# A change to a kernel

A Trainium2 kernel in Tile for eight cores. Each change is traced through the code before it is run; then its result is given, and at the end why.

## The inputs

From the reference program:

~~~python
D_MODEL = 2048
BATCH = 1
SEQ = 256
DEPTH = 2
N_MIXERS = 4
DEEPNORM_ALPHA = (2.0 * DEPTH) ** 0.25
DEEPNORM_BETA = (8.0 * DEPTH) ** -0.25
LN_EPS = 1e-5
D_FF = 4 * D_MODEL
NEG_INF = -1e30
LRU_WIDTH = D_MODEL
LRU_BLOCKS = 8
LRU_BLOCK_W = LRU_WIDTH // LRU_BLOCKS
CONV_WIDTH = 4
LRU_C = 8.0
ATTN_HEAD_DIM = 128
ATTN_HEADS = D_MODEL // ATTN_HEAD_DIM
MOBA_BLOCK = 256
MOBA_TOPK = 3
MOBA_Q_CHUNK = 16
ROPE_THETA = 500000.0
ROPE_DIM = ATTN_HEAD_DIM // 4
RWKV_HEAD_DIM = 64
RWKV_HEADS = D_MODEL // RWKV_HEAD_DIM
RWKV_DECAY_LORA = 96
RWKV_AAA_LORA = 96
RWKV_GATE_LORA = 256
RWKV_LNX_EPS = 64e-5
POOL_WINDOWS = (2, 4, 8, 16)
POOL_GROUPS = len(POOL_WINDOWS)
POOL_GROUP_W = D_MODEL // POOL_GROUPS
kernel_name = "hybrid_rglru_moba_rwkv7_pool_deepnorm"
~~~

## The kernel

This version passes the check below.

~~~python
import numpy as np
import ml_dtypes
from contextlib import ExitStack
from concourse import mybir, bass
F32 = mybir.dt.float32
BF = mybir.dt.bfloat16
AF = mybir.ActivationFunctionType
OP = mybir.AluOpType
AX = mybir.AxisListType
M8 = ("core_a", "core_b", "hbm")
D = 2048
ALPHA = 4.0 ** 0.25
EPS = 1e-5
GR = [list(range(8))]
T = 256
NX = 30
def input_shard_spec():
    return {
        "x": (None, None, M8),
        "mlp_w1": (None, None, M8),
        "mlp_w2": (None, M8, None),
        "rg_conv_w": (None, None, M8),
        "rg_conv_b": (None, M8),
        "rg_gate_a_w": (None, M8, None, None),
        "rg_gate_a_b": (None, M8, None),
        "rg_gate_x_w": (None, M8, None, None),
        "rg_gate_x_b": (None, M8, None),
        "rg_lambda": (None, M8),
        "rg_w_out": (None, None, M8),
        "moba_w_out": (None, None, M8),
        "ln_g": (None, None, M8),
        "ln_b": (None, None, M8),
    }
def _consts():
    bf = np.zeros((128, 128 + 128 + 32), np.float32)
    bf[:, :128] = np.eye(128)
    i = np.arange(128)
    bf[:, 128:256] = np.where(i[None, :] <= i[:, None], 0.0, -1e30)
    for m in range(32):
        bf[(m + 16) % 32, 256 + m] = 1.0
    pos = np.arange(T, dtype=np.float32)
    inv = (np.float32(500000.0) ** (-np.arange(0, 32, 2, dtype=np.float32) / np.float32(32))).astype(np.float32)
    ang = (pos[:, None] * inv[None, :]).astype(np.float32)
    c, s = np.cos(ang).T, np.sin(ang).T
    f = np.zeros((32, 512), np.float32)
    f[:16, :T] = c
    f[16:, :T] = c
    f[:16, T:] = -s
    f[16:, T:] = s
    return bf.astype(ml_dtypes.bfloat16), f
def kernel(tc, ins, outs):
    nc = tc.nc
    ET = mybir.EngineType
    with tc.manual_schedule(engines={ET.PE, ET.Activation, ET.DVE, ET.Pool, ET.SP}):
        _body(tc, nc, ins, outs)
def _run(gen, hooks):
    for i, _ in enumerate(gen):
        for f in hooks.get(i, ()):
            f()
def _body(tc, nc, ins, outs):
    V, S, G, PE = nc.vector, nc.scalar, nc.gpsimd, nc.tensor
    out = outs[0]
    es = ExitStack()
    cpool = es.enter_context(tc.sbuf_pool(name="cst", bufs=1))
    wpool = es.enter_context(tc.sbuf_pool(name="wts", bufs=8))
    wk = es.enter_context(tc.sbuf_pool(name="wk", bufs=2))
    est = ExitStack()
    erl = est.enter_context(tc.sbuf_pool(name="erl", bufs=1))
    acc = es.enter_context(tc.psum_pool(name="acc", bufs=4))
    tps = es.enter_context(tc.psum_pool(name="tps", bufs=1))
    H = (0, 1)
    def e1(shape, dt, name):
        return erl.tile(shape, dt, name=name)
    def t1(shape, dt, name):
        return cpool.tile(shape, dt, name=name)
    def tpt(shape, dt=BF):
        return tps.tile(shape, dt, name="tp", bufs=2)
    def stt(shape, dt=F32):
        return tps.tile(shape, dt, name="st", bufs=1)
    def acct(shape, dt=F32):
        return acc.tile(shape, dt, name="acc")
    bfc, fc = _consts()
    bfc_d = nc.inline_tensor(bfc, name="bfc")
    fc_d = nc.inline_tensor(fc, name="fc")
    RX = {}
    for l in range(2):
        for h in range(2):
            RX["y", l, h] = t1([128, 8, 2, 128], BF, f"yall{l}{h}")
            RX["yr", l, h] = t1([128, 8, 256], BF, f"yr{l}{h}")
            for s_ in range(2):
                RX["z", l, s_, h] = t1([128, 8, 2, 130], BF, f"zall{l}{s_}{h}")
                RX["st", l, s_, h] = t1([8, 256], F32, f"st8{l}{s_}{h}")
    RX["gb"] = t1([2, 8, 256], BF, "gbrow")
    cc = es.enter_context(tc.collective(replica_groups=GR, shared_outs=[v[:] for v in RX.values()], sems=NX))
    nx = [0]
    def xch(dst, src, pattern, kind, acq=None):
        sem = cc.sems[nx[0]]
        nx[0] += 1
        inc = cc.remote_dma_broadcast_einops(dst, src, remote_sem=sem, **{kind: pattern})
        cc.wait_inc(sem, inc, acquire=[dst if acq is None else acq])
    DEP = mybir.DependencyInfo(mybir.DependencyClass.Sync, mybir.DependencyReason.DATA)
    hist = []
    KD = 3
    def wload(dst, src, after=None):
        i = nc.sync.dma_start(out=dst, in_=src)
        if after is not None:
            tc.add_manual_dep(i.ins, after.ins.name, DEP, reason="pace")
        if len(hist) >= KD:
            tc.add_manual_dep(i.ins, hist[-KD].ins.name, DEP, reason="pace")
        hist.append(i)
    xo_in = e1([128, 2, 256], BF, "xo_in")
    nc.sync.dma_start(out=xo_in[:], in_=ins["x"][0].rearrange("(h p) c -> p h c", p=128))
    cb = t1([128, 288], BF, "cb")
    nc.scalar.dma_start(out=cb[:], in_=bfc_d[:, :])
    ident = cb[:, 0:128]
    maskneg = cb[:, 128:256]
    rot = cb[:, 256:288]
    prm = e1([16, 128], BF, "prm")
    row = 0
    ptab = {}
    def flat(name):
        ap = ins[name]
        return ap[tuple([slice(None)] * len(ap.shape))].flatten()
    for name, n in (("rg_conv_w", 8), ("rg_lambda", 2), ("rg_conv_b", 2), ("rg_gate_a_b", 2), ("rg_gate_x_b", 2)):
        (nc.scalar if n == 8 else G).dma_start(out=prm[row:row + n, :], in_=flat(name).rearrange("(r p) -> r p", p=128))
        ptab[name] = row
        row += n
    S.preload_act_table_set("natural_log_exp_and_others")
    pid = nc.sync.partition_id()
    win = ins["rg_w_in"][0].rearrange("(k p) c -> p k c", p=128)
    wu = wpool.tile([128, 16, 256], BF, name="w")
    def wu_load(j):
        wload(wu[:, 4 * j:4 * j + 4, :], win[:, 4 * j:4 * j + 4, bass.ds(pid * 256 + 2048, 256)])
    wu_load(0)
    wu_load(1)
    jw = t1([128, 512], BF, "jw")
    V.memset(jw[:], 0.0)
    ones = t1([128, 1], BF, "ones")
    V.memset(ones[:], 1.0)
    ones8 = t1([8, 128], F32, "ones8")
    V.memset(ones8[:], 1.0)
    cst = t1([128, 2], F32, "cstc")
    V.memset(cst[:, 0:1], 1e-18)
    V.memset(cst[:, 1:2], float(np.log(0.5)))
    us = e1([128, 2, T + 4], BF, "us")
    V.memset(us[:, :, 0:4], 0.0)
    junk = tps.tile([128, 512], F32, name="junk", bufs=1)
    def warm(n):
        for _ in range(n):
            PE.matmul(junk[:], jw[:, 0:128], jw[:], start=True, stop=True)
    xT = [RX["yr", 1, h] for h in H]
    xTo = [e1([128, 256], BF, f"xTo{h}") for h in H]
    xtp = []
    warm(4)
    for h in H:
        tp = tpt([128, 256])
        for kk in range(2):
            PE.transpose(tp[:, kk * 128:(kk + 1) * 128], xo_in[:, h, kk * 128:(kk + 1) * 128], ident)
        V.tensor_copy(xTo[h][:], tp[:])
        xch(xT[h][:], xTo[h][:], "R p f -> S p R f", "repeat")
        xtp.append(tp)
    xtrig = cc.last_trigger
    xo = t1([128, 2, T], F32, "xo")
    for h in H:
        V.tensor_scalar(xo[:, :, h * 128:(h + 1) * 128], xtp[h][:].rearrange("p (a t) -> p a t", a=2), ALPHA, None, OP.mult)
    prm2 = e1([16, 128], BF, "prm2")
    G.dma_start(out=prm2[0:8, :], in_=flat("ln_g").rearrange("(r p) -> r p", p=128))
    G.dma_start(out=prm2[8:16, :], in_=flat("ln_b").rearrange("(r p) -> r p", p=128))
    gbs = e1([2, 256], BF, "gbs")
    G.dma_start(out=gbs[0:1, :], in_=ins["ln_g"][1, 1:2, :])
    G.dma_start(out=gbs[1:2, :], in_=ins["ln_b"][1, 1:2, :])
    wga = e1([128, 2, 256], BF, "wga")
    wgx = e1([128, 2, 256], BF, "wgx")
    wu_load(2)
    wu_load(3)
    wload(wga[:], ins["rg_gate_a_w"][0, 0].rearrange("(k p) c -> p k c", p=128), after=xtrig)
    wload(wgx[:], ins["rg_gate_x_w"][0, 0].rearrange("(k p) c -> p k c", p=128))
    wg = wpool.tile([128, 16, 256], BF, name="w")
    for j in range(4):
        wload(wg[:, 4 * j:4 * j + 4, :], win[:, 4 * j:4 * j + 4, bass.ds(pid * 256, 256)])
    def load_wo(ap):
        w = wpool.tile([128, 16, 256], BF, name="w")
        r = ap.rearrange("(k p) c -> p k c", p=128)
        for j in range(4):
            wload(w[:, 4 * j:4 * j + 4, :], r[:, 4 * j:4 * j + 4, :])
        return w
    def load_w1(l, chunks=range(4), after=None):
        r = ins["mlp_w1"][l].rearrange("(k p) c -> p k c", p=128)
        ws = []
        for j in chunks:
            w = wpool.tile([128, 16, 256], BF, name="w")
            for i in range(4):
                wload(w[:, 4 * i:4 * i + 4, :], r[:, 4 * i:4 * i + 4, 256 * j:256 * j + 256], after=after)
                after = None
            ws.append(w)
        return ws
    def load_w2(l):
        r = ins["mlp_w2"][l].rearrange("(k p) c -> p k c", p=128)
        ws = []
        for j in range(4):
            w = wpool.tile([128, 8, 512], BF, name="w")
            for i in range(4):
                wload(w[:, 2 * i:2 * i + 2, :], r[:, 2 * i:2 * i + 2, 512 * j:512 * j + 512])
            ws.append(w)
        return ws
    def load_qkv():
        r = ins["moba_w_qkv"][0].rearrange("(k p) c -> p k c", p=128)
        ws = []
        for j in range(3):
            w = wpool.tile([128, 16, 256], BF, name="w")
            for i in range(4):
                wload(w[:, 4 * i:4 * i + 4, :], r[:, 4 * i:4 * i + 4, bass.ds(pid * 256 + 2048 * j, 256)])
            ws.append(w)
        return ws
    wo0 = load_wo(ins["rg_w_out"][0])
    fcs = t1([32, 512], F32, "fcs")
    nc.sync.dma_start(out=fcs[:], in_=fc_d[:, :])
    w1_0 = load_w1(0, range(0, 2))
    pp = stt([128, 16], BF)
    pr_ = e1([128, 16], F32, "pr_")
    lt = e1([128, 12], F32, "lt")
    chalf = e1([128, 2], F32, "chalf")
    diag = e1([128, 8, 128], BF, "diag")
    cw = ptab["rg_conv_w"]
    def rg_params():
        PE.transpose(pp[:], prm[:], ident[0:16, 0:16])
        V.tensor_copy(pr_[:], pp[:])
        lam = pr_[:, ptab["rg_lambda"]:ptab["rg_lambda"] + 2]
        V.tensor_scalar(lt[:, 0:2], lam, -1.0, 0.0, OP.mult, OP.max)
        V.tensor_scalar(lt[:, 2:4], lam, -1.0, None, OP.mult)
        V.tensor_tensor(lt[:, 2:4], lt[:, 2:4], lam, OP.min)
        S.activation(lt[:, 4:6], lt[:, 2:4], AF.Exp)
        S.activation(lt[:, 6:8], lt[:, 4:6], AF.Ln, bias=1.0)
        S.preload_act_table_set("exp_and_others")
        for i in range(8):
            V.tensor_scalar(diag[:, i, :], ident, pr_[:, cw + i:cw + i + 1], None, OP.mult)
        V.tensor_tensor(lt[:, 8:10], lt[:, 0:2], lt[:, 6:8], OP.add)
        V.tensor_scalar(chalf[:], lt[:, 8:10], -4.0, None, OP.mult)
    pp2 = stt([128, 16], BF)
    pc = t1([128, 16], F32, "pc")
    pca = t1([128, 16], F32, "pca")
    pgg = t1([128, 12], F32, "pgg")
    pay = {}
    gxo = t1([128, 2, T], F32, "gxo")
    def ln_params():
        PE.transpose(pp2[:], prm2[:], ident[0:16, 0:16])
        V.tensor_copy(pc[:], pp2[:])
        V.tensor_scalar(pca[:], pc[:], ALPHA, None, OP.mult)
        V.tensor_tensor(pgg[:, 0:6], pca[:, 0:6], pc[:, 2:8], OP.mult)
        V.tensor_tensor(pgg[:, 6:12], pca[:, 8:14], pc[:, 2:8], OP.mult)
        xch(RX["gb"][:], gbs[:], "R p f -> S p R f", "repeat")
        for kk in range(2):
            G.tensor_scalar(gxo[:, kk, :], xo[:, kk, :], pc[:, kk:kk + 1], None, OP.mult)
        for l in range(2):
            for s_ in range(2):
                o = (l * 2 + s_) * 2
                for h in H:
                    p = t1([128, 2, 130], BF, f"pay{l}{s_}{h}")
                    G.tensor_copy(p[:, :, 128:129], pc[:, o:o + 2].unsqueeze(2))
                    G.tensor_copy(p[:, :, 129:130], pc[:, 8 + o:10 + o].unsqueeze(2))
                    pay[l, s_, h] = p
    def et(name, dt=F32):
        return [e1([128, 2, 128], dt, f"{name}{h}") for h in H]
    uc, ub, tt = et("uc"), et("ub", BF), [e1([128, 4, 128], F32, f"tt{h}") for h in H]
    a_, th, a2, bx, hh, sq, gl, la = (et(n) for n in ("a_", "th", "a2", "bx", "hh", "sq", "gl", "la"))
    up, gp = [None, None], [None, None]
    def rowsel(r):
        return ident[0:16, r:r + 1].broadcast_to((16, 128))
    def inproj(dst, w, h):
        P = acct([128, 2, 128])
        dst[h] = P
        for m in range(2):
            for k in range(16):
                PE.matmul(P[:, m, :], w[:, k, m * 128:(m + 1) * 128], xT[h][:, k // 2, (k % 2) * 128:(k % 2 + 1) * 128], start=(k == 0), stop=(k == 15))
                if k % 8 == 7:
                    yield
    def conv(h):
        P = acct([128, 2, 128])
        for m in range(2):
            for j in range(4):
                PE.matmul(P[:, m, :], diag[:, 2 * j + m, :], us[:, m, 1 + j + 128 * h:129 + j + 128 * h], start=(j == 0), stop=False)
            PE.matmul(P[:, m, :], prm[:], rowsel(ptab["rg_conv_b"] + m), start=False, stop=True)
        S.copy(ub[h][:], P[:])
        V.tensor_copy(uc[h][:], P[:])
    def gates(h):
        P = acct([128, 4, 128])
        for g, w in enumerate((wga, wgx)):
            for m in range(2):
                d = P[:, 2 * g + m, :]
                for k in range(2):
                    PE.matmul(d, w[:, k, m * 128:(m + 1) * 128], ub[h][:, k, :], start=(k == 0), stop=False)
                PE.matmul(d, prm[:], rowsel(ptab["rg_gate_a_b"] + 2 * g + m), start=False, stop=True)
        S.activation(tt[h][:], P[:], AF.Tanh, scale=0.5)
        for m in range(2):
            V.tensor_scalar(la[h][:, m, :], tt[h][:, m, :], chalf[:, m:m + 1], chalf[:, m:m + 1], OP.mult, OP.add)
        S.activation(a_[h][:], la[h][:], AF.Exp)
        S.activation(th[h][:], la[h][:], AF.Tanh, scale=-1.0)
        V.scalar_tensor_tensor(bx[h][:], tt[h][:, 2:4, :], 1.0, uc[h][:], OP.add, OP.mult)
    def lru_a(h):
        V.tensor_tensor(a2[h][:], a_[h][:], a_[h][:], OP.mult)
        V.scalar_tensor_tensor(th[h][:], a2[h][:], 1.0, th[h][:], OP.add, OP.mult)
    def lru_b(h):
        S.activation(th[h][:], th[h][:], AF.Ln, bias=cst[:, 0:1])
        S.activation(th[h][:], th[h][:], AF.Exp, scale=0.5, bias=cst[:, 1:2])
        V.tensor_tensor(bx[h][:], bx[h][:], th[h][:], OP.mult)
        for m in range(2):
            init = 0.0 if h == 0 else hh[0][:, m, 127:128]
            V.tensor_tensor_scan(hh[h][:, m, :], a_[h][:, m, :], bx[h][:, m, :], init, OP.mult, OP.add)
    K2 = 0.7978845608028654
    def gelu_a(h):
        S.activation(sq[h][:], gp[h][:], AF.Square)
        V.tensor_scalar(sq[h][:], sq[h][:], -2 * 0.044715 * K2, -2 * K2, OP.mult, OP.add)
        V.tensor_tensor(sq[h][:], sq[h][:], gp[h][:], OP.mult)
        V.tensor_scalar(sq[h][:], sq[h][:], 80.0, None, OP.min)
    def gelu_b(h):
        S.activation(sq[h][:], sq[h][:], AF.Exp)
        S.activation(sq[h][:], sq[h][:], AF.Ln, bias=1.0)
        S.activation(sq[h][:], sq[h][:], AF.Exp, scale=-1.0)
        V.tensor_tensor(gl[h][:], sq[h][:], gp[h][:], OP.mult)
    yb = [wk.tile([128, 2, 128], BF, name="yb") for _ in H]
    def y_send(h):
        V.tensor_tensor(yb[h][:], gl[h][:], hh[h][:], OP.mult)
        xch(RX["y", 0, h][:], yb[h][:], "R p k t -> S p R k t", "repeat")
    warm(9)
    _run(inproj(up, wu, 0), {0: [rg_params]})
    S.copy(us[:, :, 4:132], up[0][:])
    _run(inproj(up, wu, 1), {0: [lambda: conv(0)], 1: [lambda: gates(0)]})
    V.tensor_copy(us[:, :, 132:260], up[1][:])
    lru_a(0)
    _run(inproj(gp, wg, 0), {0: [lambda: conv(1)], 1: [lambda: gates(1)]})
    gelu_a(0)
    S.preload_act_table_set("natural_log_exp_and_others")
    lru_a(1)
    _run(inproj(gp, wg, 1), {0: [ln_params]})
    warm(22)
    lru_b(0)
    gelu_b(0)
    y_send(0)
    gelu_a(1)
    lru_b(1)
    gelu_b(1)
    y_send(1)
    est.close()
    lt_ = es.enter_context(tc.sbuf_pool(name="late", bufs=2, reuse_waits="tile"))
    def lng(l, s, kk):
        c = (l * 2 + s) * 2 + kk
        return pc[:, c:c + 1]
    zt = {}
    stb = {}
    xab = {}
    def send_z(Pw, Pm, gres, res, l, s, h):
        p = pay[l, s, h]
        for m in range(2):
            V.scalar_tensor_tensor(p[:, m, 0:128], Pm(m), lng(l, s, m), gres[:, m, :], OP.mult, OP.add)
        xch(RX["z", l, s, h][:], p[:], "R p k f -> S p R k f", "repeat")
        z = wk.tile([128, 2, 128], F32, name="z", bufs=4)
        zt[l, s, h] = z
        zz = wk.tile([128, 2, 2, 128], BF, name="zz")
        V.tensor_tensor(z[:], Pw, res[:], OP.add)
        S.copy(zz[:, :, 0, :], z[:])
        S.activation(zz[:, :, 1, :], z[:], AF.Square)
        return zz
    def send_st(zz, l, s, h):
        sp = stt([1, 256])
        for kk in range(2):
            PE.matmul(sp[:], ones[:], zz[:, kk].rearrange("p a t -> p (a t)"), start=(kk == 0), stop=(kk == 1))
        sr = wk.tile([1, 256], F32, name="sr")
        S.copy(sr[:], sp[:])
        xch(RX["st", l, s, h][:], sr[:], "R p f -> S (R p) f", "repeat")
    def stats(l, s, h):
        tp_ = stt([128, 2, 128])
        PE.matmul(tp_[:].rearrange("p a t -> p (a t)"), ones8[:], RX["st", l, s, h][:], start=True, stop=True)
        nm = wk.tile([128, 128], F32, name="nm")
        rs = wk.tile([128, 128], F32, name="rs")
        m2 = wk.tile([128, 128], F32, name="m2")
        V.tensor_scalar(nm[:], tp_[:, 0, :], -1.0 / D, None, OP.mult)
        V.tensor_tensor(m2[:], nm[:], nm[:], OP.mult)
        V.scalar_tensor_tensor(rs[:], tp_[:, 1, :], 1.0 / D, m2[:], OP.mult, OP.subtract)
        V.tensor_scalar(rs[:], rs[:], 0.0, EPS, OP.max, OP.add)
        S.activation(rs[:], rs[:], AF.Ln)
        S.activation(rs[:], rs[:], AF.Exp, scale=-0.5)
        stb[l, s, h] = (nm, rs)
    def own_norm(l, s, h):
        z = zt[l, s, h]
        nm, rs = stb[l, s, h]
        xa = wk.tile([128, 2, 128], F32, name="xa", bufs=3)
        ga = wk.tile([128, 2, 128], F32, name="ga", bufs=3)
        G.tensor_tensor(z[:], z[:], nm[:].unsqueeze(1).broadcast_to((128, 2, 128)), OP.add)
        G.tensor_tensor(z[:], z[:], rs[:].unsqueeze(1).broadcast_to((128, 2, 128)), OP.mult)
        o = (l * 2 + s) * 2
        for kk in range(2):
            c = o + kk
            G.tensor_scalar(xa[:, kk, :], z[:, kk, :], pca[:, c:c + 1], pca[:, 8 + c:9 + c], OP.mult, OP.add)
            G.tensor_scalar(ga[:, kk, :], z[:, kk, :], pgg[:, c:c + 1], pgg[:, 6 + c:7 + c], OP.mult, OP.add)
        xab[l, s, h] = (xa, ga)
    def fold(P, nm, rs):
        gb = wk.tile([128, 2], F32, name="gb", bufs=4)
        S.copy(gb[:], P[:, 128:130])
        t = wk.tile([128, 128], F32, name="ft", bufs=3)
        V.scalar_tensor_tensor(t[:], nm[:], gb[:, 0:1], P[:, 0:128], OP.mult, OP.add)
        V.tensor_tensor(t[:], t[:], rs[:], OP.mult)
        return t, gb[:, 1:2]
    def out_proj(wo, yall, box):
        P = acct([128, 2, 128])
        box.append(P)
        for m in range(2):
            for k in range(16):
                PE.matmul(P[:, m, :], wo[:, k, m * 128:(m + 1) * 128], yall[:, k // 2, k % 2, :], start=(k == 0), stop=(k == 15))
            yield
    hTs, yrs = {}, {}
    def mlp1(ws, l, order):
        for h in H:
            hTs[l, h] = lt_.tile([128, 8, 128], BF, name="hT")
        pf, pa = [], []
        def drain(keep):
            while pf and (l, 0, pf[0][1]) in stb:
                P, h, m = pf.pop(0)
                t, b = fold(P, *stb[l, 0, h])
                pa.append((t, b, h, m))
            while len(pa) > keep:
                t, b, h, m = pa.pop(0)
                r = wk.tile([128, 128], F32, name="fr", bufs=3)
                S.activation(r[:], t[:], AF.Relu, bias=b)
                S.activation(hTs[l, h][:, m, :], r[:], AF.Square)
        for h, m in order:
            za = RX["z", l, 0, h]
            P = acct([128, 130])
            for k in range(16):
                PE.matmul(P[:], ws[m // 2][:, k, (m % 2) * 128:(m % 2 + 1) * 128], za[:, k // 2, k % 2, :], start=(k == 0), stop=(k == 15))
            pf.append((P, h, m))
            yield
            drain(1)
        drain(0)
    def mlp2(ws, l, h):
        hT = hTs[l, h]
        yp = lt_.tile([128, 16, 128], BF, name="yp")
        for g in range(4):
            P = acct([128, 4, 128])
            for i in range(4):
                m = 4 * g + i
                for k in range(8):
                    PE.matmul(P[:, i, :], ws[g][:, k, i * 128:(i + 1) * 128], hT[:, k, :], start=(k == 0), stop=(k == 7))
            if g % 2 == 0:
                V.tensor_copy(yp[:, 4 * g:4 * g + 4, :], P[:])
            else:
                S.copy(yp[:, 4 * g:4 * g + 4, :], P[:])
            if g == 3:
                xch(RX["yr", l, h][:], yp[:].rearrange("p (s m) t -> p s (m t)", s=8), "R p S f -> S p R f", "rearrange")
            yield
    zzb = {}
    def sum_send(l, h):
        yr = RX["yr", l, h]
        P = acct([128, 256])
        for r in range(8):
            PE.matmul(P[:], ident, yr[:, r, :], start=(r == 0), stop=(r == 7))
        xa, ga = xab[l, 0, h]
        zzb[l, 1, h] = send_z(P[:].rearrange("p (a t) -> p a t", a=2), lambda m: P[:, m * 128:(m + 1) * 128], ga, xa, l, 1, h)
    def proj_send(wo, l, h, mid=None):
        box = []
        _run(out_proj(wo, RX["y", l, h], box), {0: [mid] if mid else []})
        P = box[0]
        if l == 0:
            sl = slice(h * 128, (h + 1) * 128)
            ga, xa = gxo[:, :, sl], xo[:, :, sl]
        else:
            xa, ga = xab[0, 1, h]
            xa, ga = xa[:], ga[:]
        zzb[l, 0, h] = send_z(P[:], lambda m: P[:, m, :], ga, xa, l, 0, h)
    def st_send(l, s, h):
        send_st(zzb[l, s, h], l, s, h)
    proj_send(wo0, 0, 0)
    proj_send(wo0, 0, 1, lambda: st_send(0, 0, 0))
    w1_0 += load_w1(0, range(2, 4), after=cc.last_trigger)
    w2_0 = load_w2(0)
    wqkv = load_qkv()
    wo1 = load_wo(ins["moba_w_out"][0])
    w1_1 = load_w1(1)
    w2_1 = load_w2(1)
    A = [(0, m) for m in range(8)]
    B = [(1, m) for m in range(8)]
    _run(mlp1(w1_0, 0, A[0:4] + B[0:2] + A[4:6] + B[2:4] + A[6:8] + B[4:8]), {
        0: [lambda: st_send(0, 0, 1)],
        1: [lambda: stats(0, 0, 0)],
        4: [lambda: stats(0, 0, 1)],
        6: [lambda: own_norm(0, 0, 0)],
        9: [lambda: own_norm(0, 0, 1)]})
    _run(mlp2(w2_0, 0, 0), {})
    _run(mlp2(w2_0, 0, 1), {1: [lambda: sum_send(0, 0)], 2: [lambda: st_send(0, 1, 0)]})
    qk = lt_.tile([128, 4, T], BF, name="qk", bufs=1)
    vT = lt_.tile([128, 2, T], BF, name="vT", bufs=1)
    vv = lt_.tile([128, 2, 2, 128], BF, name="vv", bufs=1)
    SC = 128 ** -0.5
    def qkv(h, lag=0):
        pend, ap = [], []
        sl = slice(h * 128, (h + 1) * 128)
        za = RX["z", 0, 1, h]
        def act(dst, t, b):
            S.activation(dst, t[:], AF.Identity, bias=b)
        for j in range(6):
            P = acct([128, 130])
            w = wqkv[j // 2]
            m = j % 2
            for k in range(16):
                PE.matmul(P[:], w[:, k, m * 128:(m + 1) * 128], za[:, k // 2, k % 2, :], start=(k == 0), stop=(k == 15))
            yield
            pend.append((P, qk[:, j, sl] if j < 4 else vT[:, j - 4, sl]))
            while pend and (j >= lag):
                P, dst = pend.pop(0)
                t, b = fold(P, *stb[0, 1, h])
                ap.append((dst, t, b))
            while len(ap) > 1:
                act(*ap.pop(0))
        act(*ap.pop(0))
        yield
    def rope(h):
        sl = slice(h * 128, (h + 1) * 128)
        rp_ = stt([32, 4, 128])
        for j in range(4):
            PE.matmul(rp_[:, j, :], rot, qk[:, j, sl], start=True, stop=True)
        r1 = lt_.tile([32, 4, 128], F32, name="r1", bufs=1)
        r2 = lt_.tile([32, 4, 128], F32, name="r2", bufs=1)
        cosb = fcs[:, h * 128:(h + 1) * 128].unsqueeze(1).broadcast_to((32, 4, 128))
        sinb = fcs[:, T + h * 128:T + (h + 1) * 128].unsqueeze(1).broadcast_to((32, 4, 128))
        G.tensor_tensor(r1[:], qk[0:32, :, sl], cosb, OP.mult)
        V.tensor_tensor(r2[:], rp_[:], sinb, OP.mult)
        V.tensor_tensor(qk[0:32, :, sl], r1[:], r2[:], OP.add)
    def vtok(h):
        sl = slice(h * 128, (h + 1) * 128)
        tp = tpt([128, 2, 128])
        for i in range(2):
            PE.transpose(tp[:, i, :], vT[:, i, sl], ident)
        S.copy(vv[:, h], tp[:])
    pbs = {}
    def scores(h):
        sl = slice(h * 128, (h + 1) * 128)
        nk = (h + 1) * 128
        Sp = acct([128, 2, 256])
        for hd in range(2):
            for kb in range(h + 1):
                dst = Sp[:, hd, kb * 128:(kb + 1) * 128]
                last = kb == h
                PE.matmul(dst, qk[:, hd, sl], qk[:, 2 + hd, kb * 128:(kb + 1) * 128], start=True, stop=not last)
                if last:
                    PE.matmul(dst, ident, maskneg, start=False, stop=True)
        mx = lt_.tile([128, 2], F32, name="mx")
        V.tensor_reduce(mx[:], Sp[:, :, 0:nk], AX.X, OP.max)
        V.tensor_scalar(mx[:], mx[:], -SC, None, OP.mult)
        pr = lt_.tile([128, 2, 256], BF, name="pr", bufs=1)
        sm = lt_.tile([128, 2], F32, name="sm")
        for hd in range(2):
            S.activation(pr[:, hd, 0:nk], Sp[:, hd, 0:nk], AF.Exp, bias=mx[:, hd:hd + 1], scale=SC, accum_out=sm[:, hd:hd + 1])
        V.reciprocal(sm[:], sm[:])
        pb = lt_.tile([128, 2, 256], BF, name="pb", bufs=1)
        for hd in range(2):
            V.tensor_scalar(pb[:, hd, 0:nk], pr[:, hd, 0:nk], sm[:, hd:hd + 1], None, OP.mult)
        pbs[h] = pb
    pTs = {}
    def ptr(h):
        pb = pbs[h]
        pT = lt_.tile([128, 2, 2, 128], BF, name="pT")
        tp = tpt([128, 2, 2, 128])
        for hd in range(2):
            for kb in range(h + 1):
                PE.transpose(tp[:, hd, kb, :], pb[:, hd, kb * 128:(kb + 1) * 128], ident)
        V.tensor_copy(pT[:, :, 0:h + 1, :], tp[:, :, 0:h + 1, :])
        pTs[h] = pT
    def pv(h):
        pT = pTs[h]
        O = acct([128, 2, 128])
        for hd in range(2):
            for kb in range(h + 1):
                PE.matmul(O[:, hd, :], vv[:, kb, hd, :], pT[:, hd, kb, :], start=(kb == 0), stop=(kb == h))
        ob = wk.tile([128, 2, 128], BF, name="yb")
        S.copy(ob[:], O[:])
        xch(RX["y", 1, h][:], ob[:], "R p k t -> S p R k t", "repeat")
    _run(qkv(0), {0: [lambda: stats(0, 1, 0)], 2: [lambda: sum_send(0, 1)], 3: [lambda: st_send(0, 1, 1)], 5: [lambda: rope(0)]})
    own_norm(0, 1, 0)
    _run(qkv(1, 1), {0: [lambda: vtok(0), lambda: scores(0)], 1: [lambda: stats(0, 1, 1)], 2: [lambda: ptr(0)], 3: [lambda: pv(0)], 5: [lambda: rope(1)]})
    own_norm(0, 1, 1)
    scores(1)
    vtok(1)
    proj_send(wo1, 1, 0)
    ptr(1)
    st_send(1, 0, 0)
    pv(1)
    def outB():
        proj_send(wo1, 1, 1)
    _run(mlp1(w1_1, 1, A[0:5] + B[0:2] + A[5:8] + B[2:8]), {
        0: [lambda: stats(1, 0, 0), outB],
        2: [lambda: st_send(1, 0, 1)],
        5: [lambda: stats(1, 0, 1)],
        6: [lambda: own_norm(1, 0, 0)],
        9: [lambda: own_norm(1, 0, 1)]})
    _run(mlp2(w2_1, 1, 0), {})
    fcol = {}
    def fin_stats(h):
        st8 = RX["st", 1, 1, h]
        tp_ = stt([128, 2])
        for i in range(2):
            PE.matmul(tp_[:, i:i + 1], st8[:, i * 128:(i + 1) * 128], ones8[:, 0:1], start=True, stop=True)
        c = wk.tile([128, 6], F32, name="fc")
        cbf = wk.tile([128, 2], BF, name="fcb")
        V.tensor_scalar(c[:, 0:1], tp_[:, 0:1], -1.0 / D, None, OP.mult)
        V.tensor_tensor(c[:, 1:2], c[:, 0:1], c[:, 0:1], OP.mult)
        V.scalar_tensor_tensor(c[:, 2:3], tp_[:, 1:2], 1.0 / D, c[:, 1:2], OP.mult, OP.subtract)
        V.tensor_scalar(c[:, 2:3], c[:, 2:3], 0.0, EPS, OP.max, OP.add)
        S.activation(c[:, 3:4], c[:, 2:3], AF.Ln)
        S.activation(c[:, 4:5], c[:, 3:4], AF.Exp, scale=-0.5)
        S.activation(cbf[:, 1:2], c[:, 3:4], AF.Exp, scale=0.5)
        V.tensor_copy(cbf[:, 0:1], c[:, 0:1])
        tr = stt([2, 128], BF)
        PE.transpose(tr[:], cbf[:], ident)
        r = wk.tile([2, 128], BF, name="fr2")
        V.tensor_copy(r[:], tr[:])
        fcol[h] = (c[:, 4:5], r)
    def fin(h):
        za = RX["z", 1, 1, h]
        Ps = []
        for g in range(4):
            P = acct([128, 4, 128])
            for i in range(4):
                k = 4 * g + i
                PE.matmul(P[:, i, :], za[:, k // 2, k % 2, 0:128], ident, start=(i == 0), stop=False)
            Ps.append(P)
        fin_stats(h)
        rstd, r = fcol[h]
        ot = lt_.tile([128, 4, 512], BF, name="ot")
        gb = RX["gb"][:].rearrange("p r f -> p (r f)")
        for g in range(4):
            P = Ps[g]
            PE.matmul(P[:].rearrange("p a t -> p (a t)"), r[:], gb[:, g * 512:(g + 1) * 512], start=False, stop=True)
            if g % 2 == 0:
                V.tensor_scalar(ot[:, g, :], P[:].rearrange("p a t -> p (a t)"), rstd, None, OP.mult)
            else:
                S.activation(ot[:, g, :], P[:].rearrange("p a t -> p (a t)"), AF.Copy, scale=rstd)
            if g % 2 == 1:
                nc.sync.dma_start(out=out[0, h * 128:(h + 1) * 128, (g - 1) * 512:(g + 1) * 512], in_=ot[:, g - 1:g + 1, :].rearrange("p a f -> p (a f)"))
    _run(mlp2(w2_1, 1, 1), {1: [lambda: sum_send(1, 0)], 2: [lambda: st_send(1, 1, 0)]})
    fin(0)
    sum_send(1, 1)
    st_send(1, 1, 1)
    fin(1)
    es.close()
~~~

## The check

Each version is built for the chip and then run in the instruction-level simulator with its race detector on. The run must end, and the outputs must be finite and agree with the reference within bounds. A version can fail by a data race, a semaphore race, a deadlock, NaN or inf, wrong values, a read of memory that it has not written, or a refusal by the build. The simulator fills memory that was never written with NaN and refuses most reads of bytes that still belong to an earlier tile. Tile gives a tile its slot at its first write; tiles of one tag take their slots in the order in which the code first writes them, while other ready work may be reordered; a deadlock over slots is found when the kernel is built.

## Change 1, to the kernel above

~~~diff
--- before.py
+++ after.py
@@ -88,9 +88,12 @@
             RX["y", l, h] = t1([128, 8, 2, 128], BF, f"yall{l}{h}")
             RX["yr", l, h] = t1([128, 8, 256], BF, f"yr{l}{h}")
             for s_ in range(2):
+                if (l, s_) == (1, 1):
+                    RX["st", l, s_, h] = t1([128, 8, 6], F32, f"st8{l}{s_}{h}")
+                    RX["fin", h] = t1([128, 8, 256], BF, f"fin{h}")
+                    continue
                 RX["z", l, s_, h] = t1([128, 8, 2, 130], BF, f"zall{l}{s_}{h}")
                 RX["st", l, s_, h] = t1([8, 256], F32, f"st8{l}{s_}{h}")
-    RX["gb"] = t1([2, 8, 256], BF, "gbrow")
     cc = es.enter_context(tc.collective(replica_groups=GR, shared_outs=[v[:] for v in RX.values()], sems=NX))
     nx = [0]
     def xch(dst, src, pattern, kind, acq=None):
@@ -105,8 +108,8 @@
         i = nc.sync.dma_start(out=dst, in_=src)
         if after is not None:
             tc.add_manual_dep(i.ins, after.ins.name, DEP, reason="pace")
-        if len(hist) >= KD:
-            tc.add_manual_dep(i.ins, hist[-KD].ins.name, DEP, reason="pace")
+        if len(hist) >= KD + 1:
+            tc.add_manual_dep(i.ins, hist[-(KD if len(hist) > 4 else KD + 1)].ins.name, DEP, reason="pace")
         hist.append(i)
     xo_in = e1([128, 2, 256], BF, "xo_in")
     nc.sync.dma_start(out=xo_in[:], in_=ins["x"][0].rearrange("(h p) c -> p h c", p=128))
@@ -115,7 +118,8 @@
     ident = cb[:, 0:128]
     maskneg = cb[:, 128:256]
     rot = cb[:, 256:288]
-    prm = e1([16, 128], BF, "prm")
+    prm = e1([128, 128], BF, "prm")
+    V.memset(prm[:], 0.0)
     row = 0
     ptab = {}
     def flat(name):
@@ -131,10 +135,11 @@
     wu = wpool.tile([128, 16, 256], BF, name="w")
     def wu_load(j):
         wload(wu[:, 4 * j:4 * j + 4, :], win[:, 4 * j:4 * j + 4, bass.ds(pid * 256 + 2048, 256)])
-    wu_load(0)
-    wu_load(1)
+    for j in range(4):
+        wu_load(j)
     jw = t1([128, 512], BF, "jw")
     V.memset(jw[:], 0.0)
+    identf = t1([128, 128], F32, "identf")
     ones = t1([128, 1], BF, "ones")
     V.memset(ones[:], 1.0)
     ones8 = t1([8, 128], F32, "ones8")
@@ -171,8 +176,6 @@
     G.dma_start(out=gbs[1:2, :], in_=ins["ln_b"][1, 1:2, :])
     wga = e1([128, 2, 256], BF, "wga")
     wgx = e1([128, 2, 256], BF, "wgx")
-    wu_load(2)
-    wu_load(3)
     wload(wga[:], ins["rg_gate_a_w"][0, 0].rearrange("(k p) c -> p k c", p=128), after=xtrig)
     wload(wgx[:], ins["rg_gate_x_w"][0, 0].rearrange("(k p) c -> p k c", p=128))
     wg = wpool.tile([128, 16, 256], BF, name="w")
@@ -216,15 +219,16 @@
     fcs = t1([32, 512], F32, "fcs")
     nc.sync.dma_start(out=fcs[:], in_=fc_d[:, :])
     w1_0 = load_w1(0, range(0, 2))
-    pp = stt([128, 16], BF)
+    pp = stt([128, 128], BF)
     pr_ = e1([128, 16], F32, "pr_")
     lt = e1([128, 12], F32, "lt")
     chalf = e1([128, 2], F32, "chalf")
     diag = e1([128, 8, 128], BF, "diag")
     cw = ptab["rg_conv_w"]
     def rg_params():
-        PE.transpose(pp[:], prm[:], ident[0:16, 0:16])
-        V.tensor_copy(pr_[:], pp[:])
+        PE.transpose(pp[:], prm[:], ident)
+        V.tensor_copy(pr_[:], pp[:, 0:16])
+        V.tensor_copy(identf[:], ident)
         lam = pr_[:, ptab["rg_lambda"]:ptab["rg_lambda"] + 2]
         V.tensor_scalar(lt[:, 0:2], lam, -1.0, 0.0, OP.mult, OP.max)
         V.tensor_scalar(lt[:, 2:4], lam, -1.0, None, OP.mult)
@@ -239,33 +243,34 @@
     pp2 = stt([128, 16], BF)
     pc = t1([128, 16], F32, "pc")
     pca = t1([128, 16], F32, "pca")
-    pgg = t1([128, 12], F32, "pgg")
     pay = {}
-    gxo = t1([128, 2, T], F32, "gxo")
+    grow = t1([128, 2, 256], F32, "grow")
+    sel = e1([2, 2, 128], BF, "sel")
     def ln_params():
         PE.transpose(pp2[:], prm2[:], ident[0:16, 0:16])
         V.tensor_copy(pc[:], pp2[:])
         V.tensor_scalar(pca[:], pc[:], ALPHA, None, OP.mult)
-        V.tensor_tensor(pgg[:, 0:6], pca[:, 0:6], pc[:, 2:8], OP.mult)
-        V.tensor_tensor(pgg[:, 6:12], pca[:, 8:14], pc[:, 2:8], OP.mult)
-        xch(RX["gb"][:], gbs[:], "R p f -> S p R f", "repeat")
-        for kk in range(2):
-            G.tensor_scalar(gxo[:, kk, :], xo[:, kk, :], pc[:, kk:kk + 1], None, OP.mult)
-        for l in range(2):
-            for s_ in range(2):
-                o = (l * 2 + s_) * 2
-                for h in H:
-                    p = t1([128, 2, 130], BF, f"pay{l}{s_}{h}")
-                    G.tensor_copy(p[:, :, 128:129], pc[:, o:o + 2].unsqueeze(2))
-                    G.tensor_copy(p[:, :, 129:130], pc[:, 8 + o:10 + o].unsqueeze(2))
-                    pay[l, s_, h] = p
+        for l, s_ in ((0, 0), (0, 1), (1, 0)):
+            o = (l * 2 + s_) * 2
+            for h in H:
+                p = t1([128, 2, 130], BF, f"pay{l}{s_}{h}")
+                G.tensor_copy(p[:, :, 128:129], pc[:, o:o + 2].unsqueeze(2))
+                G.tensor_copy(p[:, :, 129:130], pc[:, 8 + o:10 + o].unsqueeze(2))
+                pay[l, s_, h] = p
+    def last_rows():
+        for i in range(2):
+            V.tensor_copy(sel[:, i, :], ident[0:2, i:i + 1].broadcast_to((2, 128)))
+        P = acct([128, 2, 256])
+        for i in range(2):
+            PE.matmul(P[:, i, :], sel[:, i, :], gbs[:], start=True, stop=True)
+        V.tensor_copy(grow[:], P[:])
     def et(name, dt=F32):
         return [e1([128, 2, 128], dt, f"{name}{h}") for h in H]
     uc, ub, tt = et("uc"), et("ub", BF), [e1([128, 4, 128], F32, f"tt{h}") for h in H]
     a_, th, a2, bx, hh, sq, gl, la = (et(n) for n in ("a_", "th", "a2", "bx", "hh", "sq", "gl", "la"))
     up, gp = [None, None], [None, None]
     def rowsel(r):
-        return ident[0:16, r:r + 1].broadcast_to((16, 128))
+        return ident[:, r:r + 1].broadcast_to((128, 128))
     def inproj(dst, w, h):
         P = acct([128, 2, 128])
         dst[h] = P
@@ -274,13 +279,13 @@
                 PE.matmul(P[:, m, :], w[:, k, m * 128:(m + 1) * 128], xT[h][:, k // 2, (k % 2) * 128:(k % 2 + 1) * 128], start=(k == 0), stop=(k == 15))
                 if k % 8 == 7:
                     yield
-    def conv(h):
+    def conv(h, e1_=None, e2_=None):
         P = acct([128, 2, 128])
         for m in range(2):
             for j in range(4):
                 PE.matmul(P[:, m, :], diag[:, 2 * j + m, :], us[:, m, 1 + j + 128 * h:129 + j + 128 * h], start=(j == 0), stop=False)
             PE.matmul(P[:, m, :], prm[:], rowsel(ptab["rg_conv_b"] + m), start=False, stop=True)
-        S.copy(ub[h][:], P[:])
+        (S.copy if h == 0 else V.tensor_copy)(ub[h][:], P[:])
         V.tensor_copy(uc[h][:], P[:])
     def gates(h):
         P = acct([128, 4, 128])
@@ -307,39 +312,53 @@
             init = 0.0 if h == 0 else hh[0][:, m, 127:128]
             V.tensor_tensor_scan(hh[h][:, m, :], a_[h][:, m, :], bx[h][:, m, :], init, OP.mult, OP.add)
     K2 = 0.7978845608028654
-    def gelu_a(h):
+    def gelu_a(h, c):
         S.activation(sq[h][:], gp[h][:], AF.Square)
-        V.tensor_scalar(sq[h][:], sq[h][:], -2 * 0.044715 * K2, -2 * K2, OP.mult, OP.add)
+        V.tensor_scalar(sq[h][:], sq[h][:], c * 0.044715 * K2, c * K2, OP.mult, OP.add)
         V.tensor_tensor(sq[h][:], sq[h][:], gp[h][:], OP.mult)
+    def gelu_exp(h):
         V.tensor_scalar(sq[h][:], sq[h][:], 80.0, None, OP.min)
-    def gelu_b(h):
         S.activation(sq[h][:], sq[h][:], AF.Exp)
         S.activation(sq[h][:], sq[h][:], AF.Ln, bias=1.0)
         S.activation(sq[h][:], sq[h][:], AF.Exp, scale=-1.0)
         V.tensor_tensor(gl[h][:], sq[h][:], gp[h][:], OP.mult)
+    def gelu_tanh(h):
+        S.activation(sq[h][:], sq[h][:], AF.Tanh)
+        V.scalar_tensor_tensor(gl[h][:], sq[h][:], 1.0, gp[h][:], OP.add, OP.mult)
     yb = [wk.tile([128, 2, 128], BF, name="yb") for _ in H]
     def y_send(h):
-        V.tensor_tensor(yb[h][:], gl[h][:], hh[h][:], OP.mult)
+        if h == 0:
+            V.tensor_tensor(yb[h][:], gl[h][:], hh[h][:], OP.mult)
+        else:
+            V.scalar_tensor_tensor(yb[h][:], gl[h][:], 0.5, hh[h][:], OP.mult, OP.mult)
         xch(RX["y", 0, h][:], yb[h][:], "R p k t -> S p R k t", "repeat")
+    def to_exp():
+        S.preload_act_table_set("natural_log_exp_and_others")
+    def first_half():
+        gelu_a(0, -2.0)
+        lru_b(0)
+        gelu_exp(0)
+        y_send(0)
+        S.preload_act_table_set("exp_and_others")
     warm(9)
-    _run(inproj(up, wu, 0), {0: [rg_params]})
+    _run(inproj(up, wu, 0), {})
     S.copy(us[:, :, 4:132], up[0][:])
-    _run(inproj(up, wu, 1), {0: [lambda: conv(0)], 1: [lambda: gates(0)]})
+    rg_params()
+    _run(inproj(up, wu, 1), {0: [lambda: conv(0)], 1: [lambda: gates(0), lambda: lru_a(0), to_exp]})
     V.tensor_copy(us[:, :, 132:260], up[1][:])
-    lru_a(0)
-    _run(inproj(gp, wg, 0), {0: [lambda: conv(1)], 1: [lambda: gates(1)]})
-    gelu_a(0)
-    S.preload_act_table_set("natural_log_exp_and_others")
+    _run(inproj(gp, wg, 0), {})
+    conv(1, V, G)
+    _run(inproj(gp, wg, 1), {0: [ln_params]})
+    first_half()
+    gates(1)
+    last_rows()
     lru_a(1)
-    _run(inproj(gp, wg, 1), {0: [ln_params]})
-    warm(22)
-    lru_b(0)
-    gelu_b(0)
-    y_send(0)
-    gelu_a(1)
+    gelu_a(1, 1.0)
+    gelu_tanh(1)
+    to_exp()
     lru_b(1)
-    gelu_b(1)
     y_send(1)
+    warm(16)
     est.close()
     lt_ = es.enter_context(tc.sbuf_pool(name="late", bufs=2, reuse_waits="tile"))
     def lng(l, s, kk):
@@ -348,17 +367,17 @@
     zt = {}
     stb = {}
     xab = {}
-    def send_z(Pw, Pm, gres, res, l, s, h):
+    def send_z(P, l, s, h):
         p = pay[l, s, h]
-        for m in range(2):
-            V.scalar_tensor_tensor(p[:, m, 0:128], Pm(m), lng(l, s, m), gres[:, m, :], OP.mult, OP.add)
+        o = (l * 2 + s) * 2
+        V.tensor_tensor(p[:, :, 0:128], P, pc[:, o:o + 2].unsqueeze(2).broadcast_to((128, 2, 128)), OP.mult)
         xch(RX["z", l, s, h][:], p[:], "R p k f -> S p R k f", "repeat")
         z = wk.tile([128, 2, 128], F32, name="z", bufs=4)
         zt[l, s, h] = z
         zz = wk.tile([128, 2, 2, 128], BF, name="zz")
-        V.tensor_tensor(z[:], Pw, res[:], OP.add)
-        S.copy(zz[:, :, 0, :], z[:])
-        S.activation(zz[:, :, 1, :], z[:], AF.Square)
+        S.copy(zz[:, :, 0, :], P)
+        S.activation(zz[:, :, 1, :], P, AF.Square)
+        S.copy(z[:], P)
         return zz
     def send_st(zz, l, s, h):
         sp = stt([1, 256])
@@ -384,15 +403,13 @@
         z = zt[l, s, h]
         nm, rs = stb[l, s, h]
         xa = wk.tile([128, 2, 128], F32, name="xa", bufs=3)
-        ga = wk.tile([128, 2, 128], F32, name="ga", bufs=3)
         G.tensor_tensor(z[:], z[:], nm[:].unsqueeze(1).broadcast_to((128, 2, 128)), OP.add)
         G.tensor_tensor(z[:], z[:], rs[:].unsqueeze(1).broadcast_to((128, 2, 128)), OP.mult)
         o = (l * 2 + s) * 2
         for kk in range(2):
             c = o + kk
             G.tensor_scalar(xa[:, kk, :], z[:, kk, :], pca[:, c:c + 1], pca[:, 8 + c:9 + c], OP.mult, OP.add)
-            G.tensor_scalar(ga[:, kk, :], z[:, kk, :], pgg[:, c:c + 1], pgg[:, 6 + c:7 + c], OP.mult, OP.add)
-        xab[l, s, h] = (xa, ga)
+        xab[l, s, h] = xa
     def fold(P, nm, rs):
         gb = wk.tile([128, 2], F32, name="gb", bufs=4)
         S.copy(gb[:], P[:, 128:130])
@@ -400,13 +417,6 @@
         V.scalar_tensor_tensor(t[:], nm[:], gb[:, 0:1], P[:, 0:128], OP.mult, OP.add)
         V.tensor_tensor(t[:], t[:], rs[:], OP.mult)
         return t, gb[:, 1:2]
-    def out_proj(wo, yall, box):
-        P = acct([128, 2, 128])
-        box.append(P)
-        for m in range(2):
-            for k in range(16):
-                PE.matmul(P[:, m, :], wo[:, k, m * 128:(m + 1) * 128], yall[:, k // 2, k % 2, :], start=(k == 0), stop=(k == 15))
-            yield
     hTs, yrs = {}, {}
     def mlp1(ws, l, order):
         for h in H:
@@ -450,38 +460,40 @@
     zzb = {}
     def sum_send(l, h):
         yr = RX["yr", l, h]
-        P = acct([128, 256])
+        xa = xab[l, 0, h]
+        P = acct([128, 2, 128])
+        Pf = P[:].rearrange("p a t -> p (a t)")
+        for kk in range(2):
+            PE.matmul(P[:, kk, :], identf[:], xa[:, kk, :], start=(kk == 0), stop=False)
         for r in range(8):
-            PE.matmul(P[:], ident, yr[:, r, :], start=(r == 0), stop=(r == 7))
-        xa, ga = xab[l, 0, h]
-        zzb[l, 1, h] = send_z(P[:].rearrange("p (a t) -> p a t", a=2), lambda m: P[:, m * 128:(m + 1) * 128], ga, xa, l, 1, h)
+            PE.matmul(Pf, ident, yr[:, r, :], start=False, stop=(r == 7))
+        zzb[l, 1, h] = send_z(P[:], l, 1, h)
     def proj_send(wo, l, h, mid=None):
-        box = []
-        _run(out_proj(wo, RX["y", l, h], box), {0: [mid] if mid else []})
-        P = box[0]
-        if l == 0:
-            sl = slice(h * 128, (h + 1) * 128)
-            ga, xa = gxo[:, :, sl], xo[:, :, sl]
-        else:
-            xa, ga = xab[0, 1, h]
-            xa, ga = xa[:], ga[:]
-        zzb[l, 0, h] = send_z(P[:], lambda m: P[:, m, :], ga, xa, l, 0, h)
+        yall = RX["y", l, h]
+        res = xo[:, :, h * 128:(h + 1) * 128] if l == 0 else xab[0, 1, h][:]
+        P = acct([128, 2, 128])
+        for m in range(2):
+            PE.matmul(P[:, m, :], identf[:], res[:, m, :], start=True, stop=False)
+            for k in range(16):
+                PE.matmul(P[:, m, :], wo[:, k, m * 128:(m + 1) * 128], yall[:, k // 2, k % 2, :], start=False, stop=(k == 15))
+            if m == 0 and mid:
+                mid()
+        zzb[l, 0, h] = send_z(P[:], l, 0, h)
     def st_send(l, s, h):
         send_st(zzb[l, s, h], l, s, h)
+    A = [(0, m) for m in range(8)]
+    B = [(1, m) for m in range(8)]
     proj_send(wo0, 0, 0)
-    proj_send(wo0, 0, 1, lambda: st_send(0, 0, 0))
+    warm(4)
+    st_send(0, 0, 0)
     w1_0 += load_w1(0, range(2, 4), after=cc.last_trigger)
     w2_0 = load_w2(0)
     wqkv = load_qkv()
     wo1 = load_wo(ins["moba_w_out"][0])
-    w1_1 = load_w1(1)
-    w2_1 = load_w2(1)
-    A = [(0, m) for m in range(8)]
-    B = [(1, m) for m in range(8)]
-    _run(mlp1(w1_0, 0, A[0:4] + B[0:2] + A[4:6] + B[2:4] + A[6:8] + B[4:8]), {
-        0: [lambda: st_send(0, 0, 1)],
-        1: [lambda: stats(0, 0, 0)],
-        4: [lambda: stats(0, 0, 1)],
+    _run(mlp1(w1_0, 0, A[0:5] + B[0:2] + A[5:8] + B[2:8]), {
+        0: [lambda: stats(0, 0, 0), lambda: proj_send(wo0, 0, 1)],
+        1: [lambda: st_send(0, 0, 1)],
+        5: [lambda: stats(0, 0, 1)],
         6: [lambda: own_norm(0, 0, 0)],
         9: [lambda: own_norm(0, 0, 1)]})
     _run(mlp2(w2_0, 0, 0), {})
@@ -490,12 +502,17 @@
     vT = lt_.tile([128, 2, T], BF, name="vT", bufs=1)
     vv = lt_.tile([128, 2, 2, 128], BF, name="vv", bufs=1)
     SC = 128 ** -0.5
+    qflush = {}
     def qkv(h, lag=0):
         pend, ap = [], []
         sl = slice(h * 128, (h + 1) * 128)
         za = RX["z", 0, 1, h]
         def act(dst, t, b):
             S.activation(dst, t[:], AF.Identity, bias=b)
+        def flush():
+            while ap:
+                act(*ap.pop(0))
+        qflush[h] = flush
         for j in range(6):
             P = acct([128, 130])
             w = wqkv[j // 2]
@@ -510,10 +527,11 @@
                 ap.append((dst, t, b))
             while len(ap) > 1:
                 act(*ap.pop(0))
-        act(*ap.pop(0))
+        flush()
         yield
     def rope(h):
         sl = slice(h * 128, (h + 1) * 128)
+        qflush[h]()
         rp_ = stt([32, 4, 128])
         for j in range(4):
             PE.matmul(rp_[:, j, :], rot, qk[:, j, sl], start=True, stop=True)
@@ -575,69 +593,63 @@
         xch(RX["y", 1, h][:], ob[:], "R p k t -> S p R k t", "repeat")
     _run(qkv(0), {0: [lambda: stats(0, 1, 0)], 2: [lambda: sum_send(0, 1)], 3: [lambda: st_send(0, 1, 1)], 5: [lambda: rope(0)]})
     own_norm(0, 1, 0)
-    _run(qkv(1, 1), {0: [lambda: vtok(0), lambda: scores(0)], 1: [lambda: stats(0, 1, 1)], 2: [lambda: ptr(0)], 3: [lambda: pv(0)], 5: [lambda: rope(1)]})
-    own_norm(0, 1, 1)
+    w1_1 = load_w1(1, range(0, 2))
+    _run(qkv(1, 1), {0: [lambda: stats(0, 1, 1)], 1: [lambda: vtok(0), lambda: scores(0)], 3: [lambda: ptr(0)], 4: [lambda: pv(0), lambda: rope(1)]})
     scores(1)
     vtok(1)
+    own_norm(0, 1, 1)
     proj_send(wo1, 1, 0)
     ptr(1)
+    pv(1)
     st_send(1, 0, 0)
-    pv(1)
+    w1_1 += load_w1(1, range(2, 4), after=cc.last_trigger)
+    w2_1 = load_w2(1)
     def outB():
         proj_send(wo1, 1, 1)
     _run(mlp1(w1_1, 1, A[0:5] + B[0:2] + A[5:8] + B[2:8]), {
         0: [lambda: stats(1, 0, 0), outB],
-        2: [lambda: st_send(1, 0, 1)],
+        1: [lambda: st_send(1, 0, 1)],
         5: [lambda: stats(1, 0, 1)],
         6: [lambda: own_norm(1, 0, 0)],
         9: [lambda: own_norm(1, 0, 1)]})
     _run(mlp2(w2_1, 1, 0), {})
-    fcol = {}
-    def fin_stats(h):
-        st8 = RX["st", 1, 1, h]
-        tp_ = stt([128, 2])
-        for i in range(2):
-            PE.matmul(tp_[:, i:i + 1], st8[:, i * 128:(i + 1) * 128], ones8[:, 0:1], start=True, stop=True)
-        c = wk.tile([128, 6], F32, name="fc")
-        cbf = wk.tile([128, 2], BF, name="fcb")
-        V.tensor_scalar(c[:, 0:1], tp_[:, 0:1], -1.0 / D, None, OP.mult)
-        V.tensor_tensor(c[:, 1:2], c[:, 0:1], c[:, 0:1], OP.mult)
-        V.scalar_tensor_tensor(c[:, 2:3], tp_[:, 1:2], 1.0 / D, c[:, 1:2], OP.mult, OP.subtract)
-        V.tensor_scalar(c[:, 2:3], c[:, 2:3], 0.0, EPS, OP.max, OP.add)
-        S.activation(c[:, 3:4], c[:, 2:3], AF.Ln)
-        S.activation(c[:, 4:5], c[:, 3:4], AF.Exp, scale=-0.5)
-        S.activation(cbf[:, 1:2], c[:, 3:4], AF.Exp, scale=0.5)
-        V.tensor_copy(cbf[:, 0:1], c[:, 0:1])
-        tr = stt([2, 128], BF)
-        PE.transpose(tr[:], cbf[:], ident)
-        r = wk.tile([2, 128], BF, name="fr2")
-        V.tensor_copy(r[:], tr[:])
-        fcol[h] = (c[:, 4:5], r)
-    def fin(h):
-        za = RX["z", 1, 1, h]
-        Ps = []
-        for g in range(4):
-            P = acct([128, 4, 128])
-            for i in range(4):
-                k = 4 * g + i
-                PE.matmul(P[:, i, :], za[:, k // 2, k % 2, 0:128], ident, start=(i == 0), stop=False)
-            Ps.append(P)
-        fin_stats(h)
-        rstd, r = fcol[h]
-        ot = lt_.tile([128, 4, 512], BF, name="ot")
-        gb = RX["gb"][:].rearrange("p r f -> p (r f)")
-        for g in range(4):
-            P = Ps[g]
-            PE.matmul(P[:].rearrange("p a t -> p (a t)"), r[:], gb[:, g * 512:(g + 1) * 512], start=False, stop=True)
-            if g % 2 == 0:
-                V.tensor_scalar(ot[:, g, :], P[:].rearrange("p a t -> p (a t)"), rstd, None, OP.mult)
-            else:
-                S.activation(ot[:, g, :], P[:].rearrange("p a t -> p (a t)"), AF.Copy, scale=rstd)
-            if g % 2 == 1:
-                nc.sync.dma_start(out=out[0, h * 128:(h + 1) * 128, (g - 1) * 512:(g + 1) * 512], in_=ot[:, g - 1:g + 1, :].rearrange("p a f -> p (a f)"))
-    _run(mlp2(w2_1, 1, 1), {1: [lambda: sum_send(1, 0)], 2: [lambda: st_send(1, 1, 0)]})
-    fin(0)
-    sum_send(1, 1)
-    st_send(1, 1, 1)
-    fin(1)
+    fz = {}
+    def last_sum(h):
+        yr = RX["yr", 1, h]
+        xa = xab[1, 0, h]
+        P = acct([128, 256])
+        n = 0
+        for kk in range(2):
+            PE.matmul(P[:, kk * 128:(kk + 1) * 128], xa[:, kk, :], identf[:], start=(kk == 0), stop=False)
+        for r in range(8):
+            for kk in range(2):
+                n += 1
+                PE.matmul(P[:, kk * 128:(kk + 1) * 128], yr[:, r, kk * 128:(kk + 1) * 128], ident, start=False, stop=(n == 16))
+        bs = wk.tile([128, 6], F32, name="bs")
+        V.bn_stats(bs[:], P[:])
+        xch(RX["st", 1, 1, h][:], bs[:], "R p f -> S p R f", "repeat")
+        zg = wk.tile([128, 256], F32, name="zg")
+        V.tensor_tensor(zg[:], P[:], grow[:, 0, :], OP.mult)
+        fz[h] = zg
+    def last_norm(h):
+        zg = fz[h]
+        c = wk.tile([128, 4], F32, name="fc")
+        V.bn_aggr(c[:, 0:2], RX["st", 1, 1, h][:].rearrange("p r f -> p (r f)"))
+        V.tensor_scalar(c[:, 1:2], c[:, 1:2], 0.0, EPS, OP.max, OP.add)
+        S.activation(c[:, 2:3], c[:, 1:2], AF.Ln)
+        S.activation(c[:, 2:3], c[:, 2:3], AF.Exp, scale=-0.5)
+        V.scalar_tensor_tensor(c[:, 3:4], c[:, 0:1], -1.0, c[:, 2:3], OP.mult, OP.mult)
+        t = wk.tile([128, 256], F32, name="lt1")
+        V.scalar_tensor_tensor(t[:], grow[:, 0, :], c[:, 3:4], grow[:, 1, :], OP.mult, OP.add)
+        o = wk.tile([128, 256], BF, name="lo")
+        V.scalar_tensor_tensor(o[:], zg[:], c[:, 2:3], t[:], OP.mult, OP.add)
+        xch(RX["fin", h][:], o[:], "R p f -> S p R f", "repeat")
+    def last_store(h):
+        nc.sync.dma_start(out=out[0, h * 128:(h + 1) * 128, :], in_=RX["fin", h][:].rearrange("p r f -> p (r f)"))
+    _run(mlp2(w2_1, 1, 1), {1: [lambda: last_sum(0)], 2: [lambda: last_norm(0)]})
+    last_store(0)
+    warm(5)
+    last_sum(1)
+    last_norm(1)
+    last_store(1)
     es.close()
~~~

### Trace

1. The diff, hunk by hunk.
 - `RX` drops `gb` and the (1,1) `z`. `st` for (1,1) becomes [128,8,6] F32, and `fin` [128,8,256] BF is added.
 - `wload` pacing: the first dependence starts at the fifth load.
 - `prm` grows to [128,128] with a memset; `identf` F32 is added; the four `wu_load`s are issued together.
 - `pp` becomes [128,128]; `rg_params` uses the full `ident` and fills `identf`.
 - `ln_params` loses `pgg`, `gxo` and the gb exchange; `last_rows` adds `sel` and `grow`.
 - `rowsel` spans 128 rows; `conv(1)` copies on DVE.
 - The gelu splits into an exp form (h=0) and a tanh form (h=1), and the front end is reordered.
 - `send_z`, `own_norm`, `sum_send` and `proj_send` put the residual through the PE.
 - `proj_send(wo0,0,1)` moves into `mlp1`; `w1_1` and `w2_1` loads move later.
 - `qkv` gains a flush, and hooks move.
 - The tail becomes `last_sum`, `last_norm`, `last_store`.

2. Semaphores: does `NX = 30` suffice? Exchanges now: xT 2, y 4, z 6, row st 6, yr 4, (1,1) st 2, fin 2, making 26. Each takes a fresh `cc.sems[nx[0]]`, so no semaphore serves two exchanges.

3. Pacing, `hist[-(KD if len(hist) > 4 else KD + 1)]`. Lengths 0 to 3 take no dependence; length 4 takes hist[-4], which is hist[0]; length 5 takes hist[-3], which is hist[2]. Every index exists and points backwards.

4. Are rows 16..127 of `prm` defined? `V.memset(prm[:], 0.0)` covers all 128 rows before the row DMAs, and Tile orders that overlap. `rowsel` makes a 128-row one-hot column, so lhsT.T @ rhs gives row r. The transpose output [128,128] BF is 256 bytes per partition, and columns 0:16 go to `pr_`.

5. Is `diag` or `identf` read early? `rg_params()` now runs after the first `inproj`, while `conv(0)` runs at yield 0 of the second, so `diag` is written earlier on DVE. `identf` is first read in `proj_send(wo0,0,0)`, far later.

6. PSUM slots of `acc` (4), by first write: up0, up1, conv0, gates0, gp0, conv1, gp1, gates1, rows, proj0. gp0 reuses up0's slot, released by `S.copy(us...)`. conv1 reuses conv0's, whose copies come before the DVE copy of up1 that conv1 needs. gp1 reuses gates0's, read by tanh long before, and gates1 reuses up1's, released by that DVE copy. `last_rows` reuses conv1's, whose last readers are its copies, earlier in DVE order. proj0 likely reuses gp0's, whose last reader is `gl` in `gelu_exp(0)`. None waits on a later instruction of its own engine.

7. Front-end arithmetic. For h=0: x·1/(1+exp(-2K(x+0.044715x³))). For h=1: `c=1.0` gives tanh(K(...)), then (tanh+1)·x, with 0.5 in `y_send`. These are the same function. The `min 80` guard stays on the exp path, and tanh needs none. `lru_b(1)` reads `hh[0]`, written in `first_half`.

8. `grow`: `sel[:, i, :]` copies ident[0:2, i] to 128 columns, so the K=2 matmul broadcasts row i of `gbs` (g, then b). P [128,2,256] F32 is 2 KiB, one bank. The second start=True clears bits only, and i=0 accumulates nothing more.

9. Accumulation in `sum_send`: the first matmul, start=True, covers columns 0:128; the next, start=False, covers 128:256. The Trainium skill (PSUM) says first_mm clears the bits of the whole bank and that a later matmul overwrites where they are clear. Thus xa seeds both halves and the eight `yr` rows add. In `proj_send`, m=1 starts after m=0 has finished all its terms, so clearing the bits there costs nothing.

10. Is the residual equivalent? Formerly P·g + res·g and z = P + res; now P holds both, and p = P·g. `xo` already carries ALPHA, and `xa` carries it through `pca`. DVE takes one PSUM input and one SBUF broadcast, which is legal. ACT and DVE both read the bank; Tile's same-bank tracking serializes them.

11. Weight slots (8): wu 1, wg 2, wo0 3, w1_0 4-7, w2_0 8-11, qkv 12-14, wo1 15. Can #11 hang, given that it needs wo0, now last read in a hook after the load in program text? PE reaches that `proj_send` after A0, which uses w1_0[0], tile #4, already loaded, and after the y and st exchanges begun earlier. Could a trigger sit behind the blocked SP load? The original issued `st_send(0,0,1)` after qkv loads that wait on `mlp1`, whose B tiles need that exchange; it passes, so triggers are not stuck behind SP loads. #16 needs w2_0[0], used up by then; #23 needs wo1, last read in `outB`, the same pattern. No cycle.

12. `mlp1` layer 0: order A0-4, B0, B1, and so on. stats(0,0,0) at 0 precedes the first drain, and stats(0,0,1) at 5 coincides with B0's yield. Live `acc` tiles stay at about two. `xa` has 3 slots: the fourth needs xa(0,0,0), read by `sum_send(0,0)`; the fifth xa(0,0,1), read by `sum_send(0,1)`; the sixth xa(0,1,0), read by `proj_send(wo1,1,0)`. All come earlier.

13. `qkv(1,1)`: stats(0,1,1) at yield 0 precedes the fold at j=1, which folds j=0 and 1. At yield 4, j=0..3 are folded and one act (j=3) is pending; `qflush[h]()` issues it before `rope(1)` reads qk 0..3. Then j=4 and j=5 act, with the final flush non-empty. `vtok(0)` precedes `pv(0)`, and `ptr(0)` at 3 precedes it too. The `pb` slot is read by `ptr(0)` before `scores(1)`.

14. Do `nm`/`rs` (2 slots) survive the delayed `own_norm(0,1,1)`? The next writer of that tag is stats(1,0,0), emitted after it and taking the slot of stats(0,1,0). This holds.

15. Tail: `last_sum` uses xa and yr as lhsT, giving [token, channel], P [128,256]. bn_stats on 256 columns writes 6 values per token; the exchange fills 8×6, and bn_aggr reads 48 values for eight equal shares. Output = zg·rstd + (g·(-mean·rstd)+b), the layernorm. `fin` slot r holds channels 256r.., so the flattened store has the right column order, and each core writes all 2048 columns. `xch` acquires `fin` before the store. The Trainium skill does not give bn_stats' layout, but six-value records with bn_aggr are used consistently.

16. Stale names: `RX["gb"]`, `gxo`, `pgg`, `fcol`, pay[1,1] and z(1,1) have no remaining readers. Space falls: `RX` drops 5,888 bytes, and removing gxo and two pays saves more than `identf` and `grow` cost; `wk` grows about 2 KiB.

17. Forecast: no fault survives. The riskiest new access is the load of w2_0[3] into wo0's slot while `proj_send(wo0,0,1)` is still ahead; it closes because that projection needs only weights loaded earlier. The remaining risk is bn_stats/bn_aggr operand rules and mixed fp32/bf16 accumulation. A pass is expected.

Verdict before the run: it passes the check (chance of passing: 83 in 100).

### Result

The version passed the check.

## Why change 1 passed

A near version read memory that it had not written, or went out of bounds:

~~~text
concourse.bass_interp.WorkerFailure: Worker process crashed during simulation: 1 (exit code 1), 2 (exit code 1), 3 (exit code 1), 4 (exit code 1), 5 (exit code 1), 6 (exit code 1), 7 (exit code 1), 8 (exit code 1)
Worker 1 raised RuntimeError: Attempt to read data for sbuf tensor qk_1461 (id: 169) accessed memory that's potentially conflicting with
- tt1_241 (line 73, id: 65)
(The other workers' errors are in this exception's `raised`, and on stderr.)
~~~

From that version to this one:

~~~diff
--- before.py
+++ after.py
@@ -503,4 +503,5 @@
     vv = lt_.tile([128, 2, 2, 128], BF, name="vv", bufs=1)
     SC = 128 ** -0.5
+    qflush = {}
     def qkv(h, lag=0):
         pend, ap = [], []
@@ -509,4 +510,8 @@
         def act(dst, t, b):
             S.activation(dst, t[:], AF.Identity, bias=b)
+        def flush():
+            while ap:
+                act(*ap.pop(0))
+        qflush[h] = flush
         for j in range(6):
             P = acct([128, 130])
@@ -523,8 +528,9 @@
             while len(ap) > 1:
                 act(*ap.pop(0))
-        act(*ap.pop(0))
+        flush()
         yield
     def rope(h):
         sl = slice(h * 128, (h + 1) * 128)
+        qflush[h]()
         rp_ = stt([32, 4, 128])
         for j in range(4):
~~~

The change could most easily have broken at the new hook `4: [lambda: pv(0), lambda: rope(1)]` in `qkv(1, 1)`. Before the change `rope(1)` ran at 5. `while len(ap) > 1` always holds one bias write back. At yield 4, j=0..3 have been folded and `act` has run for j=0, 1 and 2, while j=3 still sits in `ap`. `rope(1)` multiplies `rot` by `qk[:, j, sl]` for j=0..3, so it needs that write.

`qflush[h]()` at the head of `rope` runs `flush`, which emits the j=3 `act` first. Tile then sees a write before the read. At hook 5 the old kernel had already emitted j=3, which is what protected it.

The near version differs only by these flush lines. Its message is a read of `qk` over bytes of `tt1`, a tile of the `erl` pool closed by `est.close()`. The message does not name the instruction, but the code leaves only `rope(1)` on the j=3 columns of h=1: `rope(0)` at yield 5 and both `scores` calls come after every write of `qk` that they read. The deciding rule, that bytes still belonging to an earlier tile may not be read, comes from the check and the message. Program order in the code decides whether the write exists.

After the flush, j=4 and j=5 are still appended and emitted, so the last `flush()` loses nothing.

The trace in hindsight. The forecast was right, and step 13 decided it: it counted j=3 as pending at yield 4 and closed it with `qflush[h]()`. Step 17 ranked the `w2_0[3]` slot above this place, though the near run shows the flush to be the line that mattered.

Step 16 is false in "`wk` grows about 2 KiB": `bs`, `zg`, `lt1`, `lo` and the new `fc` add 5,248 bytes, while `ga`, the old `fc`, `fcb` and `fr2` give back 3,712, so the net is 1,536. Its 5,888 bytes recounts correctly, as do 26 semaphores and the slot numbers.

Step 11 inferred from the earlier pass, not from printed lines, that triggers are not held behind SP loads. Step 15 assumed the `bn_stats` record. The pass settles both for the simulator; chip behaviour was not run.

To carry over. When a hook that reads a software-pipelined result moves to an earlier yield, count which writes the generator is still holding back at that yield, and find the line that emits them before the read.
